# A change to a kernel

A Trainium2 kernel in Tile. Each change is traced through the code before it is run; then its result is given, and at the end why.

## The inputs

From the reference program:

~~~python
D_MODEL = 1024
BATCH = 1
SEQ = 1024
DEPTH = 1
N_MEM = 256
MIX_WIDTH = D_MODEL
ML_HEADS = 4
ML_WIDTH = MIX_WIDTH // 2
ML_HEAD_DIM = ML_WIDTH // ML_HEADS
ML_CHUNK = 64
ML_CONV = 4
SWA_HEAD_DIM = 64
SWA_WIDTH = MIX_WIDTH - ML_WIDTH
SWA_HEADS = SWA_WIDTH // SWA_HEAD_DIM
SWA_KV_HEADS = SWA_HEADS // 4
SWA_GROUP = SWA_HEADS // SWA_KV_HEADS
SWA_KV_WIDTH = SWA_KV_HEADS * SWA_HEAD_DIM
WINDOW = 128
BLOCK = 128
REL_BUCKETS = 32
REL_MAX_DIST = 128
XA_HEADS = 4
XA_HEAD_DIM = D_MODEL // XA_HEADS
D_FF = 256 * ((8 * D_MODEL // 3 + 255) // 256)
FFN_CONV = 3
ALPHA = (2.0 * DEPTH) ** 0.25
BETA = (8.0 * DEPTH) ** -0.25
EPS = 1e-5
IN_SPLITS = (2 * ML_WIDTH, 3 * ML_WIDTH, 4 * ML_WIDTH, 4 * ML_WIDTH + ML_HEADS, 4 * ML_WIDTH + 2 * ML_HEADS, 4 * ML_WIDTH + 2 * ML_HEADS + SWA_WIDTH, 4 * ML_WIDTH + 2 * ML_HEADS + SWA_WIDTH + SWA_KV_WIDTH)
N_IN = IN_SPLITS[-1] + SWA_KV_WIDTH
kernel_name = "hybrid_mlstm_swa_deepnorm_block"
f32 = jnp.float32
def setup_inputs(seed: int = 0) -> dict:
    key = jax.random.key(seed)
    ks = jax.random.split(key, 24)
    nrm = lambda k, shape, s: jax.random.normal(k, shape, f32) * s
    L = DEPTH
    return {
        'x': nrm(ks[0], (BATCH, SEQ, D_MODEL), 1.0),
        'mem': nrm(ks[1], (BATCH, N_MEM, D_MODEL), 1.0),
        'rel_bias': nrm(ks[2], (REL_BUCKETS, SWA_HEADS), 0.5),
        'w_in': nrm(ks[3], (L, D_MODEL, N_IN), D_MODEL ** -0.5),
        'ml_conv_w': nrm(ks[4], (L, ML_CONV, 2 * ML_WIDTH), ML_CONV ** -0.5),
        'ml_conv_b': nrm(ks[5], (L, 2 * ML_WIDTH), 0.02),
        'ml_i_bias': nrm(ks[6], (L, ML_HEADS), 0.1),
        'ml_f_bias': jnp.linspace(3.0, 6.0, ML_HEADS, dtype=f32)[None, :] + nrm(ks[7], (L, ML_HEADS), 0.1),
        'ml_norm_g': 1.0 + nrm(ks[8], (L, ML_WIDTH), 0.05),
        'swa_sinks': nrm(ks[9], (L, SWA_HEADS), 0.5),
        'w_out': nrm(ks[10], (L, MIX_WIDTH, D_MODEL), BETA * MIX_WIDTH ** -0.5),
        'ln1_g': 1.0 + nrm(ks[11], (L, D_MODEL), 0.05),
        'ln1_b': nrm(ks[12], (L, D_MODEL), 0.02),
        'xa_wq': nrm(ks[13], (L, D_MODEL, D_MODEL), D_MODEL ** -0.5),
        'xa_wkv': nrm(ks[14], (L, D_MODEL, 2 * D_MODEL), D_MODEL ** -0.5),
        'xa_wo': nrm(ks[15], (L, D_MODEL, D_MODEL), BETA * D_MODEL ** -0.5),
        'ln2_g': 1.0 + nrm(ks[16], (L, D_MODEL), 0.05),
        'ln2_b': nrm(ks[17], (L, D_MODEL), 0.02),
        'ffn_w_up': nrm(ks[18], (L, D_MODEL, 2 * D_FF), D_MODEL ** -0.5),
        'ffn_conv_w': nrm(ks[19], (L, FFN_CONV, 2 * D_FF), FFN_CONV ** -0.5),
        'ffn_conv_b': nrm(ks[20], (L, 2 * D_FF), 0.02),
        'ffn_w_down': nrm(ks[21], (L, D_FF, D_MODEL), BETA * D_FF ** -0.5),
        'ln3_g': 1.0 + nrm(ks[22], (L, D_MODEL), 0.05),
        'ln3_b': nrm(ks[23], (L, D_MODEL), 0.02),
    }
def setup_inputs(seed=0):
    import zlib
    import numpy as np
    out = dict(_drawn_inputs(seed))
    spreads = {}
    factors = {'ml_conv_b': 8.0,
     'ml_i_bias': 64.0,
     'ml_norm_g': 6.074,
     'swa_sinks': 23.755,
     'ln1_b': 2.748,
     'ln2_b': 2.716,
     'ffn_conv_b': 6.418,
     'ln3_b': 2.912,
     'rel_bias': 3.546}
    for name, (base, spread) in spreads.items():
        noise = np.random.default_rng([zlib.crc32(name.encode()), seed]).standard_normal(out[name].shape)
        drawn = base * np.exp(spread * noise) if base else spread * noise
        out[name] = __import__('jax').numpy.asarray(drawn.astype(out[name].dtype))
    for name, factor in factors.items():
        out[name] = (out[name] * factor).astype(out[name].dtype)
    return out
~~~

## The kernel

This version passes the check below. Parts that the changes do not touch are left out, as marked.

~~~python
from contextlib import ExitStack
import concourse.bass as bass
import concourse.tile as tile
from concourse import mybir
from concourse._compat import with_exitstack
F32 = mybir.dt.float32
F32R = mybir.dt.float32r
BF16 = mybir.dt.bfloat16
AF = mybir.ActivationFunctionType
ALU = mybir.AluOpType
AX = mybir.AxisListType.X
PSUM = bass.MemoryType.PSUM
P = 128
S = 1024
D = 1024
KT = 8
NM = 256
DFF = 2816
NFT = DFF // P
ALPHA = 2.0 ** 0.25
EPS = 1e-5
NEG = -1.0e30
@with_exitstack
def decoder_layer_kernel(ctx, tc, t, out):
    nc = tc.nc
    MUL, ADD, SUB, MAX, MIN = ALU.mult, ALU.add, ALU.subtract, ALU.max, ALU.min
    const = ctx.enter_context(tc.tile_pool(name="const", bufs=1))
    ctx.enter_context(tc.manual_schedule())
    wp = ctx.enter_context(tc.tile_pool(name="wp", bufs=3))
    act = ctx.enter_context(tc.tile_pool(name="act", bufs=4))
    resp = ctx.enter_context(tc.tile_pool(name="resp", bufs=8))
    sm = ctx.enter_context(tc.tile_pool(name="sm", bufs=4))
    mx = ctx.enter_context(tc.tile_pool(name="mx", bufs=4, space=PSUM))
    stP = ctx
    mo = stP.enter_context(tc.tile_pool(name="mo", bufs=4, space=PSUM))
    eps_c = const.tile([P, 1], F32, name="eps_c")
    nc.vector.memset(eps_c, EPS)
    warm = const.tile([P, 1], F32, name="warm")
    nc.scalar.activation(warm, eps_c, AF.Exp)
    clock = [0.0]
    side = []
    def also(gen, first=0.0):
        side.append([gen, clock[0] + first])
        return side[-1]
    def step_of(task):
        try:
            task[1] = clock[0] + next(task[0])
        except StopIteration:
            side.remove(task)
    def tick(us):
        clock[0] += us
        for task in list(side):
            if clock[0] >= task[1]:
                step_of(task)
    def drain(*tasks):
        tasks = tasks or side
        while any(task in side for task in tasks):
            for task in list(tasks):
                if task in side:
                    step_of(task)
    def then(*gens):
        for g in gens:
            yield from g
    def hi_lo(hi, lo, src):
        nc.scalar.copy(hi, src)
        nc.vector.tensor_tensor(lo, in0=src, in1=hi.bitcast(F32), op=SUB)
    cols = lambda *p: [(p + (j,), "w") for j in range(4)]
# ... lines 68 to 80 left out
    def dram(i):
        ap = t[plan[i][0][0]]
        for j in plan[i][0][1:]:
            ap = ap[j]
        return ap
    def load(n):
        while nraw[0] <= min(n, len(plan) - 1):
            r = nraw[0]
            pool = pools.get(plan[r][1], pools["w"])[0]
            raw = pool.tile([P, 1024], F32, tag="raw", name="raw")
# ... lines 91 to 99 left out
    def stage(n):
        while nsplit[0] <= min(n, len(plan) - 1):
# ... lines 102 to 106 left out
            hi = ph.tile([P, 1024], F32R, tag=th, name=th)
            lo = pl.tile([P, 1024], F32R, tag=tl, name=tl)
            hi, lo = hi[:, :w], lo[:, :w]
            for c in (slice(0, w // 2), slice(w // 2, w)) if i == 0 else (slice(0, w),):
                nc.scalar.copy(hi[:, c], raw[:, c])
            nc.vector.tensor_tensor(lo, in0=raw, in1=hi.bitcast(F32), op=SUB)
            if len(shape) == 3:
# ... lines 114 to 116 left out
    def weights(*key, ahead=1):
        i = used[0]
        assert plan[i][0] == key, (plan[i], key)
        used[0] += 1
        stage(i + ahead)
        return ready.pop(i)
    def mm3(ps, ahi, alo, bhi, blo, start, stop, more=False):
        nc.tensor.matmul(ps, lhsT=ahi, rhs=bhi, start=start, stop=False, skip_group_check=more)
        nc.tensor.matmul(ps, lhsT=ahi, rhs=blo, start=False, stop=False, skip_group_check=more)
        nc.tensor.matmul(ps, lhsT=alo, rhs=bhi, start=False, stop=stop, skip_group_check=more)
    class Split:
        def __init__(self, pool, tag):
            self.t = [[pool.tile([P, 4, 512], F32R, tag=tag, name=f"a{tag}") for _ in range(2)] for _ in range(2)]
        def hi(self, k, c=slice(None)):
            return self.t[k // 4][0][:, k % 4, c]
        def lo(self, k, c=slice(None)):
            return self.t[k // 4][1][:, k % 4, c]
    class Pair:
        def __init__(self, hi, lo):
            self.h, self.l = hi, lo
        def hi(self, k, c=slice(None)):
            return self.h[:, k, c]
        def lo(self, k, c=slice(None)):
            return self.l[:, k, c]
    def proj_cm(ps, key, x, us=0.65):
        whi, wlo = weights(*key, ahead=2)
        for k in range(KT):
            mm3(ps, whi[:, k, :], wlo[:, k, :], x.hi(k), x.lo(k), k == 0, k == KT - 1)
            tick(us)
    def mm_tiles(n):
        return [mo.tile([P, 512], F32, tag="mo", name="ps") for _ in range(n)]
    def proj_tm(key, x, n, done, nt=4, before=None):
# ... lines 149 to 152 left out
        for j, tts in ((0, a), (1, a), (0, b), (1, b), (2, a), (2, b), (3, a), (3, b)):
            if before:
                before(j, tts is a)
            if j not in ws:
                ws[j] = weights(*key, j, ahead=2 if j != 1 else 0)
            elif (j, tts) == (1, b):
                stage(used[0] + 1)
            for tt in tts:
# ... lines 161 to 168 left out
    def norm_steps(y, ln, last=0, nb=0.6, na=1.3, st=None):
        if st is None:
            st = sm.tile([P, 2, 6], F32, tag="st", name="st")
            for i in range(2):
                nc.vector.bn_stats(st[:, i, :], y[:, i * 512:(i + 1) * 512])
        mv = sm.tile([P, 2], F32, tag="mv", name="mv")
        nc.vector.bn_aggr(mv, st.rearrange("p a b -> p (a b)"))
        rs = sm.tile([P, 2], F32, tag="rs", name="rs")
        nc.gpsimd.tensor_tensor(rs[:, 1:2], in0=mv[:, 1:2], in1=eps_c, op=ADD)
        nc.gpsimd.tensor_tensor(rs[:, 0:1], in0=rs[:, 1:2], in1=mhalf[:, 0:1], op=ALU.pow)
        if last:
            for i in range(2):
                v = slice(i * 512, (i + 1) * 512)
                nc.vector.scalar_tensor_tensor(y[:, v], in0=y[:, v], scalar=mv[:, 0:1], in1=ln[:, 0, v], op0=SUB, op1=MUL)
            for i in range(2):
                v = slice(i * 512, (i + 1) * 512)
                nc.vector.scalar_tensor_tensor(y[:, v], in0=y[:, v], scalar=rs[:, 0:1], in1=ln[:, 1, v], op0=MUL, op1=ADD)
                nc.sync.dma_start(out[7 * P:8 * P, v], y[:, v])
        else:
            nm = sm.tile([P, 1], F32, tag="lnm", name="lnm")
            nc.vector.tensor_scalar(nm, mv[:, 0:1], -1.0, None, MUL)
            yield nb
            nc.scalar.activation(y, y, AF.Identity, bias=nm, scale=1.0)
            yield na
            nc.vector.scalar_tensor_tensor(y, in0=y, scalar=rs[:, 0:1], in1=ln[:, 0, :], op0=MUL, op1=MUL)
            nc.gpsimd.tensor_tensor(y, in0=y, in1=ln[:, 1, :], op=ADD)
    def channel_step(y, dst, tt, jj):
        ps = mx.tile([P, 512], F32, tag="mx", name="tps")
        for k in range(4):
            kk = jj * 4 + k
            nc.tensor.transpose(ps[:, k * P:(k + 1) * P], y[:, kk * P:(kk + 1) * P], ident)
        d = (slice(None), slice(None), slice(tt * P, (tt + 1) * P))
        hi_lo(dst.t[jj][0][d], dst.t[jj][1][d], ps.rearrange("p (k c) -> p k c", k=4))
    def channels(tiles, dst, us):
        for tt in range(4):
            for jj in range(2):
                channel_step(tiles[tt], dst, tt, jj)
                yield us
    def mixed(h, dst, us, first=0):
        for tt in range(first, 4):
            channel_step(h_tiles[4 * h + tt], dst, tt, 0)
            yield us
        for g in range(4):
            hi_lo(dst.hi(4 + g), dst.lo(4 + g), swT[h][g // 2][:, g % 2])
            yield us
    def norms(h, ln, us, keep=None):
        for tt in range(4):
            yield from norm_steps(y_t[4 * h + tt], ln)
            if keep is not None:
                nc.gpsimd.dma_start(keep[4 * h + tt], y_t[4 * h + tt])
            yield us - 1.3 - 0.6
    def load_ln(i):
        ln = wp.tile([P, 2, D], F32, tag="ln", name="ln", bufs=1)
        nc.sync.dma_start(ln, t[f"ln{i}"])
        return ln
    stA = ExitStack()
    ca = stA.enter_context(tc.tile_pool(name="ca", bufs=1))
    da = stA.enter_context(tc.tile_pool(name="da", bufs=1))
    ta = stA.enter_context(tc.tile_pool(name="ta", bufs=2))
    dr = stA.enter_context(tc.tile_pool(name="dr", bufs=1, space=bass.MemoryType.DRAM))
    maskb = ca.tile([P, 4, P], BF16, name="maskb")
    nc.vector.memset(maskb, 0.0)
    idle = mx.tile([P, 512], F32, tag="mx", name="idle")
    for _ in range(11):
        nc.tensor.matmul(idle, lhsT=maskb[:, 0, :], rhs=maskb, start=True, stop=True)
    kk = [da.tile([P, 5 * P], F32R, name=f"kk{i}") for i in range(2)]
    klo = [da.tile([P, 5 * P], F32R, name=f"klo{i}") for i in range(2)]
    swv = [da.tile([P, 5, P], F32R, name=f"swv{i}") for i in range(2)]
    halo = da.tile([P, 8, 3], F32, name="halo")
    gat = da.tile([P, 2, 4, 2, 16], F32, name="gat")
    mcol = da.tile([P, 3], F32, name="mcol")
    Cst = da.tile([P, 4, 129], F32, name="Cst")
# ... lines 241 to 244 left out
    def x_raws():
        return [resp.tile([P, 2, 512], F32, tag="res", name="xraw") for j in range(4)]
    def split_x(x, rs, j):
        d = (slice(None), slice(2 * (j % 2), 2 * (j % 2) + 2), slice(None))
        hi_lo(x.t[j // 2][0][d], x.t[j // 2][1][d], rs[j])
    def new_h(h):
        for a in range(2):
            two = resp.tile([P, 2, 512], F32, tag="res", name="ht")
            for b in range(2):
                h_tiles[4 * h + 2 * a + b] = two[:, b, :]
        swT[h] = [resp.tile([P, 2, 512], F32, tag="res", name="swT") for a in range(2)]
    def sw_put(swq, i, ps):
        ks = slice(P, 5 * P)
        for v in range(2):
            a, b = slice(v * 64, v * 64 + 64), slice(64 - v * 64, 128 - v * 64)
            if i < 4:
                nc.scalar.mul(swq[v][a, i, :], ps[a, :], 0.125)
                nc.vector.scalar_tensor_tensor(swq[v][b, i, :], in0=ps[a, :], scalar=0.125,
                                               in1=swq[v][a, i, :].bitcast(F32), op0=MUL, op1=SUB)
            else:
                nc.scalar.copy(kk[v][a, ks], ps[a, :])
                nc.scalar.copy(kk[v][b, ks], ps[a, :])
                nc.vector.tensor_tensor(klo[v][a, ks], in0=ps[a, :], in1=kk[v][a, ks].bitcast(F32), op=SUB)
    def sw_proj(h, x):
        swq = [da.tile([P, 4, 512], F32R, tag=f"swq{v}", name="swq") for v in range(2)]
        if h == 1:
            for z in (*kk, *klo):
                nc.vector.tensor_copy(z[:, 0:P], z[:, 4 * P:5 * P].bitcast(F32))
        for i in (4, 0, 1, 2, 3):
            ps = mm_tiles(1)[0]
            proj_cm(ps, ("w_cm", i), x)
            sw_put(swq, i, ps)
        return swq
    def ta_put(h, tt, ps):
        va = da.tile([P, 4, 129], F32, tag="va", name="va", bufs=5)
        nc.gpsimd.memset(va[:, :, 128:129], 1.0)
        va_t[4 * h + tt] = va
        nc.scalar.copy(va[:, 0, 0:128], ps[:, 0:128])
        hi_lo(swv[0][:, tt + 1, :], swv[1][:, tt + 1, :], ps[:, 128:256])
        for d in range(2):
            nc.vector.tensor_copy(gat[:, :, tt, d, 0:4], ps[:, 256:264].rearrange("p (a b) -> p a b", a=2))
    def tm_a(h, x):
        for z in swv:
            nc.vector.tensor_copy(z[:, 0, :], z[:, 4, :].bitcast(F32))
        proj_tm(("w_ta",), x, 264, lambda tt, ps: ta_put(h, tt, ps))
    def ta_first():
# ... lines 291 to 294 left out
        def fetch(j):
            if j:
                load(j)
            else:
                raw = wp.tile([P, 1024], F32, tag="raw", name="raw")
                raws[0] = (raw[:, :528], (P, 2, 264))
                nraw[0] = 1
            for q in range(2):
                if j == 0:
                    nc.sync.dma_start(raw[:, 264 * q:264 * q + 264], t["w_ta"][0, :, q])
                nc.sync.dma_start(rs[j][:, q], t["xT"][0, j, :, q])
        def split(j):
            stage(j)
            ws.append(weights("w_ta", j, ahead=0))
            for q in range(2):
                hi_lo(x.hi(2 * j + q), x.lo(2 * j + q), rs[j][:, q])
# ... lines 311 to 327 left out
        for tt in range(4):
            ta_put(0, tt, pss[tt])
        return x
    def tm_v(h, x, before=None):
        def done(tt, ps):
            nc.scalar.copy(va_t[4 * h + tt][:, 1:4, 0:128], ps[:, 0:384].rearrange("p (a b) -> p a b", a=3))
        proj_tm(("w_tv",), x, 384, done, before=before)
    def tm_o(h, x, before=None, after=None):
        def done(tt, ps):
            if tt == 2 and after:
                after()
            og = h_tiles[4 * h + tt]
            nc.scalar.activation(og, ps, AF.Tanh, scale=0.5)
            nc.vector.scalar_tensor_tensor(og, in0=og, scalar=1.0, in1=g2, op0=ADD, op1=MUL)
        proj_tm(("w_to",), x, 512, done, before=before)
    def qk_steps(i, ps, dst):
        xc = ta.tile([P, 515], F32, tag="xc", name="xc", bufs=1)
        nc.gpsimd.tensor_copy(xc[:, 0:3], halo[:, i, :])
        nc.scalar.copy(xc[:, 3:515], ps)
        nc.gpsimd.tensor_copy(halo[:, i, :], xc[:, 512:515])
        cv = ta.tile([P, 512], F32, tag="cv", name="cv", bufs=1)
# ... lines 349 to 356 left out
        th = ta.tile([P, 512], F32, tag="th", name="th", bufs=1)
# ... lines 358 to 360 left out
    def qk_proj(h, x):
        qk = [da.tile([P, 4, 512], F32, tag=f"qk{i}", name="qk") for i in range(2)]
        for i in range(8):
            ps = mm_tiles(1)[0]
            proj_cm(ps, ("w_cm", 5 + i), x)
            also(qk_steps(i, ps, qk[i // 4][:, i % 4, :]))
            tick(0)
        return qk
    def swa_logits(h, tt, p, swq):
        kb = 1 if 4 * h + tt == 0 else 0
        kv = p // 2
        lg = mx.tile([P, 2, 256], F32, tag="mx", name="lg")
        lv = lg[:, :, kb * P:]
        for b in range(2):
            g, ts_, ks = (2 * p + b) % 4, slice(tt * P, (tt + 1) * P), slice((tt + kb) * P, (tt + 2) * P)
            nc.tensor.matmul(lv[:, b, :], lhsT=swq[kv][:, g, ts_], rhs=kk[kv][:, ks], start=True, stop=False)
            nc.tensor.matmul(lv[:, b, :], lhsT=swq[kv][:, g, ts_], rhs=klo[kv][:, ks], start=False, stop=True)
        L = ta.tile([P, 2, 257], F32, tag="L", name="L", bufs=3)
        nc.gpsimd.tensor_copy(L[:, :, 256], nsnk[:, 2 * p:2 * p + 2])
        nm = sm.tile([P, 2], F32, tag="nm", name="nm")
        sums = sm.tile([P, 2], F32, tag="ssum", name="ssum")
# ... lines 382 to 387 left out
    def swa_exp(h, tt, p, kb, L, nm, sums):
        for b in range(2):
            Lv = L[:, b, kb * P:257]
            nc.scalar.activation(Lv, Lv, AF.Exp, bias=nm[:, b:b + 1], scale=-1.0, accum_out=sums[:, b:b + 1])
    def swa_norm(h, tt, p, kb, L, nm, sums):
        nc.vector.reciprocal(sums, sums)
        for b in range(2):
            Lv = L[:, b, kb * P:256]
            if b < 0:
                nc.scalar.mul(Lv, Lv, sums[:, b:b + 1])
            else:
                nc.vector.tensor_scalar(Lv, Lv, sums[:, b:b + 1], None, MUL)
        return h, tt, p, kb, L
    def swa_turn(h, tt, p, kb, L):
        tp = mx.tile([P, 2, 2, P], F32, tag="mx", name="tp")
        for m in range(kb, 2):
            for b in range(2):
                nc.tensor.transpose(tp[:, m, b, :], L[:, b, m * P:(m + 1) * P], ident)
        pt = [ta.tile([P, 2, 256], F32R, tag=f"pt{v}", name="pt", bufs=2) for v in range(2)]
        tv = tp.rearrange("p m a b -> p m (a b)")
        hi_lo(pt[0][:, kb:, :], pt[1][:, kb:, :], tv[:, kb:, :])
        return h, tt, p, kb, pt
    def swa_values(h, tt, p, kb, pt):
        pv = mx.tile([P, 2, P], F32, tag="mx", name="pv")
        pf = pv.rearrange("p a b -> p (a b)")
        for m in range(kb, 2):
            cc = tt + m
            mm3(pf, swv[0][:, cc, :], swv[1][:, cc, :], pt[0][:, m, :], pt[1][:, m, :], m == kb, m == 1)
        r = slice(64 * (p // 2), 64 * (p // 2) + 64)
        nc.scalar.copy(swT[h][p % 2][r, :, tt * P:(tt + 1) * P], pv[r])
    def swa(h, swq, us):
        items = [(h, tt, p) for tt in range(4) for p in (0, 2, 1, 3)]
        lg, turned = [], []
        for n in range(len(items) + 4):
            if len(turned) == 2 or n == len(items) + 3:
                swa_values(*turned.pop(0))
            if n > 1 and lg:
                turned.append(swa_turn(*lg.pop(0)[:5]))
            if n >= len(items):
# ... lines 427 to 434 left out
    KC = 0.25 * (P ** -0.5)
    def gates(h, res, us):
        ips = mx.tile([P, 512], F32, tag="mx", name="ips")
        nc.tensor.transpose(ips[:, 0:P], gat[:, 0].rearrange("p a b c -> p (a b c)"), ident)
        nc.tensor.transpose(ips[:, P:2 * P], gat[:, 1].rearrange("p a b c -> p (a b c)"), ident)
        it = ta.tile([P, P], F32, tag="g_i", name="it", bufs=1)
        ft = ta.tile([P, P], F32, tag="g_f", name="ft", bufs=1)
        nc.scalar.activation(it, ips[:, 0:P], AF.Identity, bias=gb[:, 0:1])
        nc.scalar.activation(ft, ips[:, P:2 * P], AF.Identity, bias=gb[:, 1:2])
        e = ta.tile([P, P], F32, tag="g_e", name="e", bufs=1)
# ... lines 445 to 449 left out
        bc = ta.tile([P, P], F32, tag="g_b", name="bc", bufs=1)
        nc.vector.tensor_tensor_scan(bc, one_r, ft, 0.0, MUL, ADD)
        R = ta.tile([P, 4, P], F32, tag="g_R", name="R", bufs=1)
        nc.vector.tensor_tensor(R[:, 0, :], in0=it, in1=bc, op=SUB)
        cm = ta.tile([P, P], F32, tag="g_m", name="cm", bufs=1)
# ... lines 455 to 469 left out
        cps = mx.tile([P, 512], F32, tag="mx", name="cps")
        for q in range(4):
            nc.tensor.transpose(cps[:, q * P:(q + 1) * P], R[:, q, :], ident)
        col = ta.tile([P, 4, 4, 4], F32, tag="g_c", name="col", bufs=2)
# ... lines 474 to 476 left out
        for n, src in enumerate((cm, R[:, 1, :])):
            bd = ta.tile([P, 4, P], F32, tag="qw", name="bd", bufs=1)
            nc.vector.tensor_tensor(bd, in0=src.unsqueeze(1).to_broadcast([P, 4, P]),
                                    in1=delta[:, n, :].unsqueeze(2).to_broadcast([P, 4, P]), op=MUL)
            bs = ta.tile([P, 4, P], F32R, tag=f"bs{n}", name="bs", bufs=1)
            yield 1.3
            nc.scalar.copy(bs, bd)
            yield 1.3
            nc.vector.scalar_tensor_tensor(bs, in0=bs.bitcast(F32), scalar=delta[:, 2, 0:1], in1=bd,
                                           op0=MUL, op1=ADD)
            res.append(bs)
    def mlstm(h, qk, res, us):
        q, k = qk
        for tt in range(4):
# ... lines 491 to 494 left out
            bps = mx.tile([P, 4, P], F32, tag="mx", name="bps")
            nc.tensor.matmul(bps, lhsT=identb, rhs=maskb, start=True, stop=False)
            nc.tensor.matmul(bps, lhsT=selr[:, tt, :], rhs=bds[0], start=False, stop=True)
            E_ = ta.tile([P, 4, P], F32, tag="E", name="E_", bufs=1)
            for hd in range(4):
                nc.scalar.activation(E_[:, hd, :], bps[:, hd, :], AF.Exp, bias=col[:, 0, tt, hd:hd + 1], scale=1.0)
            sps = mx.tile([P, 4, P], F32, tag="mx", name="sps")
            for hd in range(4):
                nc.tensor.matmul(sps[:, hd, :], lhsT=k[:, hd, cs], rhs=q[:, hd, cs], start=True, stop=True)
            wps = mx.tile([P, 4, P], F32, tag="mx", name="wps")
            nc.tensor.matmul(wps, lhsT=selr[:, tt, :], rhs=bds[1], start=True, stop=True)
            qw = ta.tile([P, 4, P], F32, tag="qw", name="qw", bufs=1)
            nc.vector.tensor_tensor(qw, in0=wps, in1=q[:, :, cs], op=MUL)
            dec = sm.tile([P, 4], F32, tag="dec", name="dec")
            nc.vector.tensor_copy(dec, wps[:, :, 127])
            kps = mx.tile([P, 4, P], F32, tag="mx", name="kps")
            for hd in range(4):
                nc.tensor.transpose(kps[:, hd, :], k[:, hd, cs], ident)
            kw = ta.tile([P, 4, P], F32, tag="kw", name="kw", bufs=1)
# ... lines 514 to 516 left out
            hn = ta.tile([P, 4, P], F32, tag="hn", name="hn", bufs=1)
            nvs = []
            for a in range(2):
                np_ = mx.tile([P, 512], F32, tag="mx", name="np_")
                nv = np_[:, 0:258].rearrange("p (a b) -> p a b", a=2)
                for b in range(2):
                    hd = 2 * a + b
                    nc.tensor.matmul(nv[:, b, :], lhsT=qw[:, hd, :], rhs=Cst[:, hd, :], start=True, stop=False)
                    nc.tensor.matmul(nv[:, b, :], lhsT=E_[:, hd, :], rhs=va[:, hd, :], start=False, stop=True)
                nvs.append(nv)
            kvs = []
            for a in range(2) if c < 7 else ():
                kvp = mx.tile([P, 512], F32, tag="mx", name="kvp")
                kvv = kvp[:, 0:258].rearrange("p (a b) -> p a b", a=2)
                for b in range(2):
                    hd = 2 * a + b
                    nc.tensor.matmul(kvv[:, b, :], lhsT=kw[:, hd, :], rhs=va[:, hd, :], start=True, stop=True)
                kvs.append(kvv)
            dn = sm.tile([P, 4], F32, tag="dn", name="dn")
            st = sm.tile([P, 4, 6], F32, tag="mst", name="mst")
            mv = sm.tile([P, 4, 2], F32, tag="mmv", name="mmv")
# ... lines 538 to 545 left out
            d2 = sm.tile([P, 4], F32, tag="d2", name="d2")
# ... lines 547 to 560 left out
    def load_res(h):
        for tt in range(4):
            c = 4 * h + tt
            y_t[c] = resp.tile([P, D], F32, tag="res", name="y")
            nc.sync.dma_start(y_t[c], t["x"][c * P:(c + 1) * P, :])
    def add_res(h, tt, ch, ps):
        yv = y_t[4 * h + tt][:, ch * 512:(ch + 1) * 512]
        nc.vector.scalar_tensor_tensor(yv, in0=yv, scalar=ALPHA, in1=ps, op0=MUL, op1=ADD)
    def out_cols(h, wname, x, ch, before=None):
        proj_tm((wname, ch), x, 512, lambda tt, ps: add_res(h, tt, ch, ps), before=before)
    ident = const.tile([P, P], F32, name="ident")
    nc.gpsimd.dma_start(ident, t["ident"])
    mhalf = const.tile([P, 4], F32, name="mhalf")
    nc.gpsimd.memset(mhalf, -0.5)
    rb = ta.tile([33, 8], F32, tag="rb", name="rb", bufs=1)
    nc.gpsimd.memset(rb, 1.0)
    nc.gpsimd.dma_start(rb[0:32, :], t["rel_bias"])
    oh = ta.tile([33, 384], F32, tag="xc", name="oh", bufs=1)
    nc.gpsimd.dma_start(oh, t["onehot"])
    gb = ca.tile([P, 2], F32, name="gb")
    nc.gpsimd.dma_start(gb, t["gate_b"])
    mlc = ca.tile([P, 8, 5], F32, name="mlc")
    nc.gpsimd.dma_start(mlc, t["ml_conv"])
    nsnk = ca.tile([P, 8], F32, name="nsnk")
    nc.gpsimd.dma_start(nsnk, t["sinks"])
    delta = ca.tile([P, 3, 4], F32, name="delta")
    nc.gpsimd.dma_start(delta, t["delta"])
    g2 = ca.tile([P, 512], F32, name="g2")
    selr = ca.tile([P, 4, P], F32R, name="selr")
# ... lines 590 to 594 left out
    one_r = ca.tile([P, P], F32, name="one_r")
    nc.gpsimd.memset(one_r, 1.0)
    identb = ca.tile([P, P], BF16, name="identb")
# ... lines 598 to 600 left out
    btab = wp.tile([P, 8, 256], F32, tag="ln", name="btab", bufs=1)
    def bias_table():
        ups = mx.tile([P, 512], F32, tag="mx", name="ups")
        nc.tensor.matmul(ups[0:8, 0:384], lhsT=rb, rhs=oh, start=True, stop=True)
        ubs = ta.tile([8, 384], F32, tag="th", name="ubs", bufs=1)
        nc.scalar.copy(ubs, ups[0:8, 0:384])
        us_ = dr.tile([8, 384], F32, name="us")
        nc.gpsimd.dma_start(us_, ubs)
        ud = dr.tile([P, 8, 384], F32, name="ud")
# ... lines 610 to 614 left out
        selw = ta.tile([P, 512], F32, tag="kw", name="selw", bufs=1)
        nc.gpsimd.dma_start(selw, t["sel"])
        nc.gpsimd.dma_start(g2, t["norm_g"])
        yield 8.0
        nc.scalar.copy(selr, selw)
        nc.gpsimd.tensor_scalar(g2, g2, 0.5, None, MUL)
    also(bias_table(), 10.8)
# ... lines 622 to 633 left out
    def turn_x(j, first):
        if (j, first) == (2, True):
            x1.append(Split(act, "A"))
            for i in range(2):
                split_x(x1[0], rs1, i)
    def turn_rest():
        for i in range(2, 4):
            split_x(x1[0], rs1, i)
    tm_o(0, x, before=turn_x, after=turn_rest)
    drain()
    x = x1[0]
    also(mlstm(0, qk, gt0, 6.25))
    new_h(1)
    swq = sw_proj(1, x)
    tm_o(1, x)
    drain()
    tm_a(1, x)
    also(gates(1, gt1, 2.7))
# ... lines 652 to 654 left out
    def turn_h(j, first):
        if (j, first) == (2, True):
            hT.append(Split(act, "A"))
            hT.append(also(mixed(0, hT[0], 1.9)))
    tm_v(1, x, before=turn_h)
    hT, task = hT
    load_res(0)
    also(mlstm(1, qk, gt1, 3.35), 3.0)
    out_cols(0, "w_out", hT, 0, before=lambda j, first: drain(task) if (j, first) == (2, True) else None)
    drain(s1)
    mraw = wp.tile([P, KT, NM], F32, tag="ln", name="mraw", bufs=1)
    nc.sync.dma_start(mraw, t["memT"])
    out_cols(0, "w_out", hT, 1)
    drain()
    stA.close()
    low = ctx.enter_context(tc.tile_pool(name="low", bufs=3))
    pools["y"] = (wp, (wp, "wlo"), (low, "gr"))
    pools["z"] = (wp, (low, "gr"), (low, "gr"))
    fconv = low.tile([P, 2 * NFT, 4], F32, name="fconv", bufs=1)
    low.tile([P, 120], F32, name="pad", bufs=1)
    act2 = ctx.enter_context(tc.tile_pool(name="act2", bufs=8))
    spill = ctx.enter_context(tc.tile_pool(name="spill", bufs=1, space=bass.MemoryType.DRAM))
    nc.sync.dma_start(fconv, t["fconv"])
    stB = ExitStack()
    wm = stB.enter_context(tc.tile_pool(name="wm", bufs=2))
    pools["m"] = (wm, (wm, "whi"), (wm, "wlo"))
    def b_pair(shape, name):
        return Pair(*[act2.tile(shape, F32R, tag="B", name=name) for _ in range(2)])
# ... lines 683 to 691 left out
    for ch in range(2):
        def put(m, ps):
            ns = slice(ch * 512, (ch + 1) * 512)
            hi_lo(Vt.h[:, m, ns], Vt.l[:, m, ns], ps)
        proj_tm(("wv", ch), mem, 512, put, nt=2)
        if ch == 0:
            ln = load_ln(1)
    drain()
    load_res(1)
    x1T = Split(act, "A")
    also(then(norms(0, ln, 5.5), channels(y_t[0:4], x1T, 1.6)), 1.0)
    for ch in range(2):
        out_cols(1, "w_out", hT, ch)
    drain()
    Kt = b_pair([P, KT, NM], "Kt")
    for i in range(0, KT, 2):
        pss = mm_tiles(2)
        for d in range(2):
            proj_cm(pss[d][:, 0:NM], ("wk", i + d), mem, 0.33)
            hi_lo(Kt.h[:, i + d, :], Kt.l[:, i + d, :], pss[d][:, 0:NM])
    drain()
    stB.close()
    tb = stB.enter_context(tc.tile_pool(name="tb", bufs=1))
    also(norms(1, ln, 8.0), 2.0)
    def attend(hd, q2, oT, us):
        pT = tb.tile([P, 2, 2, 512], F32R, tag="pT", name="pT")
        prs = []
        for t2 in range(2):
            lg = mx.tile([P, 2, NM], F32, tag="mx", name="xl")
# ... lines 721 to 725 left out
            nm = sm.tile([P, 2], F32, tag="xnm", name="xnm")
            nc.vector.tensor_reduce(nm, lg, axis=AX, op=MAX, negate=True)
            nc.vector.tensor_scalar(nm, nm, 0.0625, None, MUL)
            pr = tb.tile([P, 2, NM], F32, tag="pr", name="pr", bufs=2)
            su = sm.tile([P, 2], F32, tag="xsu", name="xsu")
            for a in range(2):
                nc.scalar.activation(pr[:, a, :], lg[:, a, :], AF.Exp, bias=nm[:, a:a + 1], scale=0.0625,
                                     accum_out=su[:, a:a + 1])
            prs.append(pr)
            yield 0.65
            nc.vector.reciprocal(su, su)
            for a in range(2):
                nc.vector.tensor_scalar(pr[:, a, :], pr[:, a, :], su[:, a:a + 1], None, MUL)
            yield us - 0.65
        for t2 in range(2):
            tp = mx.tile([P, 2, 2, P], F32, tag="mx", name="xtp")
            for m in range(2):
                for a in range(2):
                    nc.tensor.transpose(tp[:, m, a, :], prs[t2][:, a, m * P:(m + 1) * P], ident)
            cs = slice(t2 * 256, t2 * 256 + 256)
            hi_lo(pT[:, 0, :, cs], pT[:, 1, :, cs], tp.rearrange("p m a b -> p m (a b)"))
            yield us
        for d in range(2):
            kt = 2 * hd + d
            vs = slice(kt * P, (kt + 1) * P)
            ps = mx.tile([P, 512], F32, tag="mx", name="xo")
            for m in range(2):
                mm3(ps, Vt.hi(m, vs), Vt.lo(m, vs), pT[:, 0, m, :], pT[:, 1, m, :], m == 0, m == 1)
            hi_lo(oT.hi(kt), oT.lo(kt), ps)
            yield us
    def queries(xT):
        oT = Split(act2, "B")
        for hd in range(4):
            q2 = []
            for d in range(2):
                ps = mm_tiles(1)[0]
                proj_cm(ps, ("wq", 2 * hd + d), xT)
                q = tb.tile([P, 2, 512], F32R, tag="q2", name="q2", bufs=3)
                hi_lo(q[:, 0, :], q[:, 1, :], ps)
                q2.append(q)
            also(attend(hd, q2, oT, 2.0), 0.7)
        return oT
    def settle(j, first):
        if (j, first) == (3, True):
            drain()
    oT = queries(x1T)
    out_cols(0, "wo", oT, 0, before=settle)
    ln = load_ln(2)
    x1T = Split(act, "A")
    also(channels(y_t[4:8], x1T, 1.6))
    out_cols(0, "wo", oT, 1)
    drain()
    x2d = [spill.tile([P, D], F32, name="x2d") for _ in range(8)]
    also(norms(0, ln, 8.0, x2d), 1.0)
    oT = queries(x1T)
    out_cols(1, "wo", oT, 0, before=settle)
    drain()
    stB.close()
    xt = ctx.enter_context(tc.tile_pool(name="xt", bufs=4, reuse_waits="tile"))
    def parts(pool, tag, bufs):
        return [pool.tile([P, 4, 512], F32R, tag=tag, name="xc", bufs=bufs) for _ in range(2)]
    x0 = Split(act, "A")
    B11, B21 = x0.t
    B22, T1 = parts(act2, "B", 8), parts(act2, "B", 8)
    T2, T3 = parts(xt, "T", 4), parts(xt, "T", 4)
    T4 = []
    also(channels(y_t[0:4], x0, 1.5))
    def turn(src, dst, tt, us=0.8):
        while opened[0] == 2:
            yield 0.3
        opened[0] += 1
        ps = mx.tile([P, 512], F32, tag="mx", name="tps")
        for k in range(4):
            nc.tensor.transpose(ps[:, k * P:(k + 1) * P], src[:, k * P:(k + 1) * P], ident)
        c = slice(tt * P, (tt + 1) * P)
        pv = ps.rearrange("p (k c) -> p k c", k=4)
        yield us
        nc.scalar.copy(dst[0][:, :, c], pv)
        yield us
        nc.vector.tensor_tensor(dst[1][:, :, c], in0=pv, in1=dst[0][:, :, c].bitcast(F32), op=SUB)
        opened[0] -= 1
    K1, K2 = slice(0, 512), slice(512, 1024)
    def sub(dst, x, y, eng=nc.vector):
        eng.tensor_tensor(dst, in0=x, in1=y, op=SUB)
    def column_steps(tt):
        ya, yb = y_t[tt], y_t[4 + tt]
        yield from norm_steps(yb, ln, 0, 2.15, 2.6)
        sub(ya[:, K1], yb[:, K1], ya[:, K1], nc.gpsimd)
        yield 3.4
        nc.sync.dma_start(x2d[4 + tt], yb)
        yield from turn(yb[:, K2], B22, tt)
        sub(yb[:, K1], yb[:, K1], yb[:, K2], nc.gpsimd)
        yield 0.5
        yield from turn(ya[:, K1], T1, tt)
        sub(yb[:, K2], yb[:, K2], ya[:, K1], nc.gpsimd)
        yield 1.5
        yield from turn(yb[:, K1], T3, tt)
        sub(ya[:, K2], ya[:, K2], yb[:, K2], nc.gpsimd)
        yield from turn(yb[:, K2], T2, tt)
        turned.append(tt)
    def last_cols():
        pss = mm_tiles(4)
        ws = []
        for tt in range(4):
            for j in range(4):
                if tt == 0:
                    ws.append(weights("wo", 1, j, ahead=2 if j < 2 else 0))
                if (tt, j) == (1, 0):
                    up_loads(-1)
                for kk in range(2):
                    k, c = 2 * j + kk, slice(tt * P, (tt + 1) * P)
                    mm3(pss[tt], oT.hi(k, c), oT.lo(k, c), ws[j][0][:, kk, :], ws[j][1][:, kk, :], k == 0, k == KT - 1)
                    tick(0.68)
                if (tt, j) in ((3, 0), (3, 1), (3, 2)):
                    next(slots)
            add_res(1, tt, 1, pss[tt])
            columns.append(also(column_steps(tt)))
            tick(0)
    NB = 4
    seq = []
    for i in range(NB):
        seq += [("P1", i), ("P2", i)]
    for i in range(NFT):
        seq += [("P1", i)] if i >= NB else [("P5", i), ("P6", i)] if i == 0 else [("P6", i)]
        if i:
            seq += [("P4", i - 1), ("P3", i - 1)]
        seq += [("P2", i), ("P6", i)] if i >= NB else []
        seq += [("P5", i), ("P7", i)] if i else [("P7", i)]
    seq += [("P4", NFT - 1), ("P3", NFT - 1)]
    where = {s: n for n, s in enumerate(seq)}
    ad = [spill.tile([P, S], F32, name="ad") for _ in range(NFT)]
    blocks, nblk = {}, [0]
    vraw, graw, sums, pairs = {}, {}, {}, {}
    def up_load(d, pool, tag, i, n):
        raw = pool.tile([P, 1024], F32, tag=tag, name="raw")
        nc.sync.dma_start(raw.rearrange("p (a b) -> p a b", a=KT), t["w_up"][n])
        d[i] = raw
    loads = [(where["P1", i] - 4, i, True) for i in range(NB)]
    for i in range(NFT):
        n = (where["P1", i] if i >= NB else min(where["P5", i], where["P6", i])) - 4
        loads += [(n, i, "v"), (n, i, "g")]
    nload = [0]
    def up_loads(n):
        while nload[0] < len(loads) and loads[nload[0]][0] <= n:
            _, i, kind = loads[nload[0]]
            if kind == "g":
                up_load(graw, low, "gr", i, 2 * i)
            else:
                up_load(vraw, wp, "raw", i, 2 * i + 1)
            nload[0] += 1
    def sums_of(p, i):
        if p == "P6":
            s = sums["P6", i] = wp.tile([P, 2, 512], F32, tag="wlo", name="ws")
            sub(s[:, 0], graw[i][:, K1], vraw[i][:, K1])
            nc.vector.tensor_tensor(s[:, 1], in0=graw[i][:, K2], in1=s[:, 0], op=ADD)
        elif p == "P5":
            s = sums["P5", i] = wp.tile([P, 2, 512], F32, tag="wlo", name="ws")
            nc.vector.tensor_tensor(s[:, 0], in0=graw[i][:, K1], in1=graw[i][:, K2], op=ADD)
        elif p == "P3":
            sub(sums["P5", i][:, 1], vraw[i][:, K2], sums["P6", i][:, 1])
    def block(p, i):
        if p in ("P1", "P2"):
            return vraw[i][:, K1 if p == "P1" else K2]
        if p == "P4":
            return graw[i][:, K2]
        return sums["P6" if p in "P7 P6" else "P5", i][:, 1 if p in "P6 P3" else 0]
    upper = []
    def block_hi(p, i):
        n = where[p, i]
        if n < 3 or n >= 2 * NB and p in ("P1", "P2"):
            w = wp.tile([P, 2, 512], F32R, tag="whi", name="blk")
        else:
            if not upper:
                upper.extend(act2.tile([P, 4, 512], F32R, tag="B", name="blk2") for _ in range(2))
            m = nblk[0] % 4
            w = upper[m // 2][:, 2 * (m % 2):2 * (m % 2) + 2]
            nblk[0] += 1
        src = block(p, i)
        nc.scalar.copy(w[:, 0], src)
        blocks[p, i] = (w, src)
    def block_lo(p, i):
        w, src = blocks[p, i]
        sub(w[:, 1], src, w[:, 0].bitcast(F32))
    def slot_steps():
        for n in range(-3, len(seq)):
            up_loads(n + 5)
            if n + 4 < len(seq):
                sums_of(*seq[n + 4])
            if 0 <= n + 3 < len(seq):
                block_hi(*seq[n + 3])
            if 0 <= n + 2 < len(seq):
                block_lo(*seq[n + 2])
            yield n
    slots = slot_steps()
    turned, columns, opened = [], [], [0]
    last_cols()
    def bank(pool, tag):
        return pool.tile([P, 512], F32, tag=tag, name="upp")
    def product(p, i, ps, x, start):
        w = blocks.pop((p, i))[0]
        for k in range(4):
            c = slice(k * P, (k + 1) * P)
            mm3(ps, w[:, 0, c], w[:, 1, c], x[0][:, k], x[1][:, k], start and k == 0, k == 3, True)
            tick(0.68)
    def add(dst, ps, y):
        nc.vector.tensor_tensor(dst, in0=ps, in1=y, op=ADD)
    def wide():
        return resp.tile([P, S], F32, tag="res", name="uc")
    def taps(u, x, i):
        nc.scalar.activation(u, x, AF.Identity, bias=fconv[:, i, 3:4], scale=fconv[:, i, 2:3])
        yield 2.0
        for d in (1, 2):
            nc.vector.scalar_tensor_tensor(u[:, d:S], in0=x[:, 0:S - d], scalar=fconv[:, i, 2 - d:3 - d],
                                           in1=u[:, d:S], op0=MUL, op1=ADD)
    def gated_steps(i, st):
        ug = wide()
        yield from taps(ug, st["c2"], 2 * i)
        uv = wide()
        yield 2.7
        nc.scalar.activation(ug, ug, AF.Gelu_apprx_tanh)
        yield from taps(uv, st["c1"], 2 * i + 1)
        yield 2.7
        nc.vector.tensor_tensor(ug, in0=ug, in1=uv, op=MUL)
        nc.gpsimd.dma_start(ad[i], ug)
    def run_slot(p, i):
        st = pairs.setdefault(i, {})
        early = i < NB
        if p == "P1":
            st["b"] = bank(mo, "mo")
            product(p, i, st["b"], B11, True)
            if early:
                drain(columns[i])
            st["c1"] = wide()
            nc.scalar.copy(st["c1"][:, K2 if early else K1], st["b"])
        elif p == "P2":
            ps = st["b"] if early else bank(mo, "mo")
            product(p, i, ps, B21, not early)
            if early:
                nc.scalar.copy(st["c1"][:, K1], ps)
            else:
                add(st["c1"][:, K1], ps, st["c1"][:, K1])
        elif p == "P6":
            if early:
                st["b"] = bank(mo, "mo")
            product(p, i, st["b"], T2, early)
            if early:
                add(park[:, i % 2, K1], st["b"], st["c1"][:, K2])
            else:
                nc.scalar.copy(st["c1"][:, K2], st["b"])
        elif p == "P5":
            st["c"] = bank(mx, "mx")
            product(p, i, st["c"], T1, True)
        elif p == "P7":
            product(p, i, st["b"], T3, False)
            st["c2"] = wide()
            if early:
                add(st["c2"][:, K2], st["b"], st["c1"][:, K2])
            else:
                nc.scalar.copy(st["c2"][:, K2], st["b"])
            add(st["c2"][:, K2], st["c"], st["c2"][:, K2])
        elif p == "P4":
            product(p, i, st["b"], T4, False)
            if early:
                add(st["c2"][:, K1], st["b"], st["c1"][:, K2])
            else:
                nc.scalar.copy(st["c2"][:, K1], st["b"])
        elif p == "P3":
            product(p, i, st["c"], B22, False)
            add(st["c1"][:, K2], st["c"], park[:, i % 2, K1] if early else st["c1"][:, K2])
            also(gated_steps(i, st), 0.7)
            del pairs[i]
    def last_turns():
        for tt in range(4):
            while tt not in turned:
                yield 0.7
            yield from turn(y_t[tt][:, K2], T4, tt)
            yield 0.5
    order = [(h, j) for h in range(2) for j in range(NFT)]
    draw, dsp = {}, {}
    nd = [0, 0]
    def down_load(n):
        while nd[0] <= min(n, len(order) - 1):
            h, j = order[nd[0]]
            d = wp.tile([P, 1024], F32, tag="raw", name="raw")
            nc.sync.dma_start(d, t["w_down"][j])
            a = low.tile([P, 512], F32, tag="gr", name="araw")
            nc.sync.dma_start(a, ad[j][:, 512 * h:512 * h + 512])
            draw[h, j] = (d, a)
            nd[0] += 1
    def down_split(n):
        while nd[1] <= min(n, len(order) - 1):
            m = nd[1]
            down_load(m + 1)
            d, a = draw.pop(order[m])
            if m == 0:
                w = [wp.tile([P, 1024], F32R, tag="whi", name="dw") for _ in range(2)]
            else:
                w = act2.tile([P, 2, 1024], F32R, tag="B", name="dw")
                w = [w[:, 0], w[:, 1]]
            if m % 2 == 0:
                gated[0] = xt.tile([P, 4, 512], F32R, tag="T", name="ag")
            g = gated[0][:, 2 * (m % 2):2 * (m % 2) + 2]
            hi_lo(g[:, 0], g[:, 1], a)
            hi_lo(*w, d)
            dsp[order[m]] = (g, w)
            nd[1] += 1
    gated = [None]
    def down_mm(ps, h, j, tt, ch, first, last, cols=None):
        g, w = dsp[h, j]
        c = slice(tt * P, (tt + 1) * P)
        v = cols or slice(512 * ch, 512 * ch + 512)
        mm3(ps, g[:, 0, c], g[:, 1, c], w[0][:, v], w[1][:, v], first, last, (h, tt, ch) == (1, 3, 1))
        tick(0.68 if cols is None else 0.34)
    def last_norm(c):
        yield from norm_steps(y_t[c], ln, 0, 0.95, 2.35)
        nc.sync.dma_start(out[c * P:(c + 1) * P, :], y_t[c])
    def res_load(h):
        for tt in range(4):
            c = 4 * h + tt
            y_t[c] = resp.tile([P, D], F32, tag="res", name="y")
            nc.sync.dma_start(y_t[c], x2d[c])
    LAST = 5
    banks = {}
    def open_banks(h, tt):
        pool, tag = (mo, "mo") if tt % 2 == 0 else (mx, "mx")
        for ch in range(2):
            banks[h, tt, ch] = bank(pool, tag)
    def tile_mm(h, j, tts):
        for tt in tts:
            if (h, tt, 0) not in banks:
                open_banks(h, tt)
            for ch in range(2):
                down_mm(banks[h, tt, ch], h, j, tt, ch, j == 0, j == NFT - 1)
    for n, (p, i) in enumerate(seq[:-2]):
        next(slots)
        if n == 0:
            T4 += parts(act2, "B", 8)
            turns = also(last_turns(), 1.0)
        if (p, i) == ("P5", 0):
            drain(*columns)
        if (p, i) == ("P4", 0):
            drain(turns)
        if (p, i) == ("P6", 0):
            park = wp.tile([P, 2, D], F32, tag="ln", name="park", bufs=1)
        run_slot(p, i)
        if i == NFT - 1 and p in ("P6", "P5", "P7"):
            down_split({"P6": 0, "P5": 1, "P7": 2}[p])
    tile_mm(0, 0, (0, 1))
    ln = load_ln(3)
    for j, s in enumerate(seq[-2:], 1):
        next(slots, None)
        run_slot(*s)
        down_split(j + 2)
        tile_mm(0, j, (0, 1))
    drain()
    for j in range(3):
        tile_mm(0, j, (2, 3))
    res_load(0)
    for h in range(2):
        for j in range(0 if h else 3, NFT - LAST):
            down_split(22 * h + j + 2)
            if h and j == 4:
                res_load(1)
            tile_mm(h, j, range(4))
        for tt in range(4):
            c = 4 * h + tt
            final = h == 1 and tt == 3
            st = sm.tile([P, 3, 6], F32, tag="st3", name="st", bufs=1) if final else None
            for j in range(NFT - LAST, NFT):
                if tt == 0:
                    down_split(22 * h + j + 2)
                for ch in range(2):
                    if not final:
                        down_mm(banks[h, tt, ch], h, j, tt, ch, False, j == NFT - 1)
            if final:
                for ch, b in ((1, 0), (0, None), (1, 1)):
                    v = slice(512 * ch, 512 * ch + 512) if b is None else slice(512 + 256 * b, 768 + 256 * b)
                    ps = banks[h, tt, ch][:, slice(0, 512) if b is None else slice(256 * b, 256 * b + 256)]
                    for j in range(NFT - LAST, NFT):
                        down_mm(ps, h, j, tt, ch, False, j == NFT - 1, v)
                    yv = y_t[c][:, v]
                    nc.vector.scalar_tensor_tensor(yv, in0=yv, scalar=ALPHA, in1=ps, op0=MUL, op1=ADD)
                    nc.vector.bn_stats(st[:, ch + (b or 0), :], yv)
                drain()
                drain(also(norm_steps(y_t[c], ln, 1, st=st)))
            else:
                for ch in range(2):
                    add_res(h, tt, ch, banks[h, tt, ch])
                also(last_norm(c))
                tick(0)
_OUT = ((1024, 1024), "float32")
def _layout(inp):
    import numpy as np
    a = {k: np.asarray(v) for k, v in inp.items()}
    def cm(w):
        n = w.shape[1] // 128
        return w.reshape(8, 128, n, 128).transpose(2, 1, 0, 3)
    def tm(w):
        return w.reshape(4, 2, 128, w.shape[1]).transpose(0, 2, 1, 3)
    def tm2(w):
        return np.stack([tm(w[:, :512]), tm(w[:, 512:])])
    def rows(v):
        return np.broadcast_to(v, (128, v.shape[-1]))
    r = {}
    x = a["x"][0]
    r["x"] = x
    r["xT"] = x.T.reshape(4, 2, 128, 2, 512).transpose(3, 0, 2, 1, 4)
    r["memT"] = a["mem"][0].T.reshape(8, 128, 256).transpose(1, 0, 2)
    w = a["w_in"][0]
    sq = w[:, 2056:2568].reshape(1024, 2, 4, 64).transpose(0, 2, 1, 3).reshape(1024, 512)
    r["w_cm"] = np.concatenate([cm(sq), cm(w[:, 2568:2696]), cm(w[:, 0:1024])])
    r["w_ta"] = tm(np.concatenate([w[:, 1024:1152], w[:, 2696:2824], w[:, 2048:2056]], axis=1))
    r["w_tv"] = tm(w[:, 1152:1536])
    r["w_to"] = tm(w[:, 1536:2048])
    r["ml_conv"] = np.concatenate([a["ml_conv_w"][0], a["ml_conv_b"]]).reshape(5, 8, 128).transpose(2, 1, 0)
    gb = np.zeros((4, 2, 16, 2), np.float32)
    gb[:, :, 0:4, 0] = a["ml_i_bias"][0]
    gb[:, :, 0:4, 1] = a["ml_f_bias"][0]
    r["gate_b"] = gb.reshape(128, 2)
# ... lines 1145 to 1175 left out
    large = 16 + (np.log(nf / np.float32(16)) / np.float32(np.log(8.0)) * np.float32(16)).astype(np.int32)
    bucket = np.where(n < 16, n, np.minimum(large, 31))
    valid = (dist >= 0) & (dist < 128)
    oh = np.zeros((33, 384), np.float32)
# ... lines 1180 to 1183 left out
def kernel(**inputs):
# ... lines 1185 to 1190 left out
    for name, a in arrays.items():
        feed[f"in_{name}"] = a
        t[name] = nc.dram_tensor(f"in_{name}", a.shape, mybir.dt.from_np(a.dtype), kind="ExternalInput").ap()
    out = nc.dram_tensor("out_0", _OUT[0], F32, kind="ExternalOutput").ap()
# ... lines 1195 to 1199 left out
~~~

## The check

Each version is built for the chip and then run in the instruction-level simulator with its race detector on. The run must end, and the outputs must be finite and agree with the reference within bounds. A version can fail by a data race, a semaphore race, a deadlock, NaN or inf, wrong values, a read of memory that it has not written, or a refusal by the build. The simulator fills memory that was never written with NaN and refuses most reads of bytes that still belong to an earlier tile. Tile gives a tile its slot at its first write; tiles of one tag take their slots in the order in which the code first writes them, while other ready work may be reordered; a deadlock over slots is found when the kernel is built. The race detector takes semaphore waits and drains, with what follows from them, as order. Queue order serves between TensorE's matmuls and transposes, except in the row-tile case below; on another engine it does not order a compute instruction's write after an earlier compute instruction's read, whatever the distance. It also counts as data races, when nothing orders them, two engines on one PSUM bank and 32-partition quadrant, reads included; two matmuls from different row tiles of one tiling mode into one bank and quadrant; and two Pool instructions in which different Q7 cores both read or both write the same 16 partitions, the cores being counted from each operand's start partition. A wait on an engine's compute instruction covers its earlier compute instructions. Most reads of SBUF or PSUM bytes last written under another tensor's name are refused, padding included.

## Change 1, to the kernel above

~~~diff
--- before.py
+++ after.py
@@ -810,8 +810,8 @@
     def column_steps(tt):
         ya, yb = y_t[tt], y_t[4 + tt]
         yield from norm_steps(yb, ln, 0, 2.15, 2.6)
-        sub(ya[:, K1], yb[:, K1], ya[:, K1], nc.gpsimd)
         yield 3.4
+        sub(ya[:, K1], yb[:, K1], ya[:, K1])
         nc.sync.dma_start(x2d[4 + tt], yb)
         yield from turn(yb[:, K2], B22, tt)
         sub(yb[:, K1], yb[:, K1], yb[:, K2], nc.gpsimd)
@@ -842,15 +842,12 @@
             columns.append(also(column_steps(tt)))
             tick(0)
     NB = 4
-    seq = []
-    for i in range(NB):
-        seq += [("P1", i), ("P2", i)]
-    for i in range(NFT):
-        seq += [("P1", i)] if i >= NB else [("P5", i), ("P6", i)] if i == 0 else [("P6", i)]
-        if i:
-            seq += [("P4", i - 1), ("P3", i - 1)]
+    seq = [(p, i) for i in (0, 1) for p in ("P1", "P2")] + [("P1", 2), ("P1", 3), ("P2", 2)]
+    seq += [("P5", 0), ("P6", 0), ("P2", 3), ("P7", 0), ("P6", 1), ("P4", 0), ("P3", 0), ("P5", 1), ("P7", 1)]
+    for i in range(2, NFT):
+        seq += [("P6" if i < NB else "P1", i), ("P4", i - 1), ("P3", i - 1)]
         seq += [("P2", i), ("P6", i)] if i >= NB else []
-        seq += [("P5", i), ("P7", i)] if i else [("P7", i)]
+        seq += [("P5", i), ("P7", i)]
     seq += [("P4", NFT - 1), ("P3", NFT - 1)]
     where = {s: n for n, s in enumerate(seq)}
     ad = [spill.tile([P, S], F32, name="ad") for _ in range(NFT)]
@@ -860,7 +857,7 @@
         raw = pool.tile([P, 1024], F32, tag=tag, name="raw")
         nc.sync.dma_start(raw.rearrange("p (a b) -> p a b", a=KT), t["w_up"][n])
         d[i] = raw
-    loads = [(where["P1", i] - 4, i, True) for i in range(NB)]
+    loads = [(min(where["P1", i], 2 * i) - 4, i, True) for i in range(NB)]
     for i in range(NFT):
         n = (where["P1", i] if i >= NB else min(where["P5", i], where["P6", i])) - 4
         loads += [(n, i, "v"), (n, i, "g")]
@@ -892,7 +889,7 @@
     upper = []
     def block_hi(p, i):
         n = where[p, i]
-        if n < 3 or n >= 2 * NB and p in ("P1", "P2"):
+        if n < 3 or n > 7 and p in ("P1", "P2"):
             w = wp.tile([P, 2, 512], F32R, tag="whi", name="blk")
         else:
             if not upper:
@@ -947,14 +944,25 @@
         yield 2.7
         nc.vector.tensor_tensor(ug, in0=ug, in1=uv, op=MUL)
         nc.gpsimd.dma_start(ad[i], ug)
+    def finish(tt):
+        while columns[tt] in side:
+            for task in columns:
+                if task in side:
+                    step_of(task)
     def run_slot(p, i):
         st = pairs.setdefault(i, {})
-        early = i < NB
-        if p == "P1":
+        early = 2 <= i < NB
+        if p == "P1" and i < 2:
+            st["b"] = bank(mo, "mo")
+            product(p, i, st["b"], B11, True)
+        elif p == "P2" and i < 2:
+            st["a"] = bank(mo, "mo")
+            product(p, i, st["a"], B21, True)
+        elif p == "P1":
             st["b"] = bank(mo, "mo")
             product(p, i, st["b"], B11, True)
             if early:
-                drain(columns[i])
+                finish(i)
             st["c1"] = wide()
             nc.scalar.copy(st["c1"][:, K2 if early else K1], st["b"])
         elif p == "P2":
@@ -1061,6 +1069,12 @@
         if n == 0:
             T4 += parts(act2, "B", 8)
             turns = also(last_turns(), 1.0)
+        if (p, i) in (("P1", 2), ("P1", 3)):
+            finish(i - 2)
+            st = pairs[i - 2]
+            st["c1"] = wide()
+            nc.scalar.copy(st["c1"][:, K1], st["b"])
+            add(st["c1"][:, K1], st["a"], st["c1"][:, K1])
         if (p, i) == ("P5", 0):
             drain(*columns)
         if (p, i) == ("P4", 0):
~~~

### Trace

1. The diff, hunk by hunk.
 - `column_steps`: the `sub` into `ya[:, K1]` moves from Pool to Vector and to after `yield 3.4` (`res` tiles).
 - `seq`: positions 4 to 10 are reordered, so `where` changes.
 - `loads`: the first four thresholds use `min(where["P1", i], 2 * i)`. The v/g thresholds change through `where` (tags `raw` and `gr`, sync queue).
 - `block_hi`: `n >= 2 * NB` becomes `n > 7` (tags `whi` and `B`).
 - `finish(tt)`: new, it steps all columns.
 - `run_slot`: `early` is now i = 2, 3. For i < 2, P1 and P2 each take a `mo` bank.
 - Main loop: before P1,2 and P1,3, `c1` of i-2 is built (`res`, `mo`).

2. Moved `sub`. Both inputs and the output are fp32 SBUF on 128 partitions, all from partition 0, so the op is legal on Vector. `yb[:, K1]` is written by the Pool add in `norm_steps` before it. The T1 turn and `sub(yb[:, K2], yb[:, K2], ya[:, K1], nc.gpsimd)` still come after it. The earlier transposes of `ya` belong to `channels`, and the move only puts the write later. This closes.

3. New `seq`: 0 P1,0; 1 P2,0; 2 P1,1; 3 P2,1; 4 P1,2; 5 P1,3; 6 P2,2; 7 P5,0; 8 P6,0; 9 P2,3; 10 P7,0; 11 P6,1; 12 P4,0; 13 P3,0; 14 P5,1; 15 P7,1; 16 P6,2. The old order had P2,3 at 7, P5,0 at 8 and P6,0 at 9. From 10 on the two agree.

4. `mo` banks, 4 buffers. P1,0, P2,0, P1,1 and P2,1 take four. Before P1,2, `add(st["c1"][:, K1], st["a"], st["c1"][:, K1])` ends the use of bank a of i = 0, so P1,2 has a bank. Before P1,3 bank a of i = 1 ends likewise. Then b0, b1, b2 and b3 are live, and P2,2 and P2,3 end b2 and b3. The count never passes 4.

5. Arithmetic for i < 2. Bank b holds P1 and bank a holds P2, so `c1[:, K1]` is P1+P2. P6 runs with `start` equal to `early`, which is False, so it adds onto P1 as for i >= 4. The PSUM page of the Trainium skill says a matmul without `first_mm` adds where the bit is set, and P1 set it. The rest follows the i >= 4 path, and `park` is used for i = 2 and 3 only. This closes.

6. `finish`: can it spin for ever on `opened[0] == 2`? `last_turns` holds at most one opening, so a column holds the other, and `finish` steps all columns. It ends. `c1` of 0 to 3 is written after finish(0), finish(2), finish(1) and finish(3), each of which ends one `yb`, so four `res` slots serve four tiles.

7. Load thresholds. First four: min(0,0)-4 = -4, then -2, 0, and min(5,6)-4 = 1. For i = 0 the v/g pair has n = min(7, 8)-4 = 3; the old value was min(8, 9)-4 = 4. For i = 1 it is 11-4 = 7, as before.

8. Trips of `slot_steps`, each of which runs `up_loads(n + 5)` first.
 - Before it: `up_loads(-1)` loads vraw[0] and vraw[1].
 - n = -3: `up_loads(2)` loads vraw[2] and vraw[3]; `block_hi(P1,0)`.
 - n = -2: `up_loads(3)` now meets 3 <= 3 and runs `up_load(vraw, wp, "raw", 0, 1)`. Then come `block_hi(P2,0)` and `block_lo(P1,0)`.
 - n = -1: `block_hi(P1,1)`, `block_lo(P2,0)`.
 - n = 0: `block_hi(P2,1)`, `block_lo(P1,1)`.
 - n = 1: `block_lo(P2,1)`.

 In the old code the second load of i = 0 came at n = -1, after `block_hi(P2,0)`.

9. Which tile does `block_hi(P2,0)` read? `up_load` ends with `d[i] = raw`, so at n = -2 the dictionary entry vraw[0] is replaced before `src = block(p, i)`. `block` returns `vraw[i][:, K1 if p == "P1" else K2]`, so the source is the second copy of vraw[0], not the first. The weight bytes would be the same, as both load `t["w_up"][1]`. The question is whether that copy can ever arrive.

10. Slots of tag `raw`: pool `wp` has `bufs=3` and the tile sets none of its own. In first-write order the tiles are v0, v1, v2, v3, v0'.
 - v0, v1 and v2 fill the three slots.
 - v3 takes the slot of v0, which is free after `block_lo(P1,0)`; that is now its last reader.
 - v0' then needs v1, v2 or v3 to end. v1 ends only after `block_lo(P2,1)` at n = 1; v2 and v3 end later still, with P2,2 and P2,3.

11. What those readers wait for. `block_hi(P2,0)` is `nc.scalar.copy(w[:, 0], src)` with src in v0', so it waits for the DMA of v0'. `block_hi(P1,1)` and `block_hi(P2,1)`, which read v1, come later on the Scalar queue, and the ScalarE queue is strict FIFO by the PSUM page of the Trainium skill. `block_lo(P2,0)` on Vector also needs that copy and stands ahead of `block_lo(P1,1)` and `block_lo(P2,1)`.
 The cycle: DMA v0' waits for the release of v1; the release waits for `block_lo(P2,1)`; that waits for `block_hi(P2,1)`; that stands behind `block_hi(P2,0)`; and that waits for DMA v0'.

12. Could reordering break it? The kernel enters `manual_schedule()`. Apart from that, the `whi` tile of P1,1 is first written after that of P2,0, since tiles of one tag are first written in code order. So P1,1 cannot pass, v1 keeps its readers pending, and the cycle stands on every schedule. v2 and v3 offer no way out: the sync queue emits v0' at n = -2, and their blocks come at n >= 1 on the same Scalar queue.

13. Do other repeats share this? vraw[1] is reloaded at n = 2, after `block_hi(P2,1)` at n = 0. vraw[2] is reloaded at n = 7, after P2,2 at n = 3. vraw[3] is reloaded at n = 12, after P2,3 at n = 6. Only i = 0 is caught.

14. Remaining place: `n > 7` equals the old `n >= 8`. P2,3, now at 9, uses `whi`; its three slots hold blocks 0 to 2, long read by step 6. The `wlo` sums of P5,0, P6,0 and P6,1 fill three buffers, and P5,1 follows at n = 10, after P7,0 and P3,0 have used P6,0. Both close.

15. Weighing: the single fault is the load of vraw[0] moved one step too early by P5,0 at position 7. It makes `block_hi(P2,0)` read a tile whose slot depends on later work on the same queues. It is certain, it comes before any main-loop product, and it is a cycle over slots that the build should find. The forecast is a deadlock.

Verdict before the run: it deadlocks (chance of passing: 3 in 100).

### Result

The version deadlocked.

~~~text
DeadlockException: Deadlock detected!
Tile raw_6998 (needed by I-6999, InstDMACopy from kernel.py::858) is waiting for a slot of tag 'raw' (without tag= or offset=, a tile's tag is its name) of pool 'wp' (bufs=3); all of that tag's slots are held by raw_6851, raw_6980, raw_6982.
If the tiles on a line above must be live at the same time, raise bufs= for their tag or give some of them another tag.
  line 1209, in kernel: with tile.TileContext(nc) as tc:
~~~

## Trying a fix

Step 11 found this cycle. raw_6998, written by I-6999 at line 858, is its v0'; holders raw_6851, raw_6980 and raw_6982 fit v1, v2, v3. One repair is to issue that reload only after `block_hi("P2", 0)`; no other repeat is early.

~~~diff
--- before.py
+++ after.py
@@ -860,5 +860,5 @@
     loads = [(min(where["P1", i], 2 * i) - 4, i, True) for i in range(NB)]
     for i in range(NFT):
-        n = (where["P1", i] if i >= NB else min(where["P5", i], where["P6", i])) - 4
+        n = where["P1", i] - 4 if i >= NB else max(min(where["P5", i], where["P6", i]) - 4, where["P2", i] + 3)
         loads += [(n, i, "v"), (n, i, "g")]
     nload = [0]
~~~

The i = 0 threshold becomes max(3, 4) = 4, so the reload moves to trip -1, after `block_hi("P2", 0)`; thresholds 7, 12 and 17 for i = 1 to 3 stay. Its slot then awaits v1, released at trip 1. The new risk is the v1 reload, issued at trip 2 and waiting until trip 4 for v2 while column 3's store queues behind it; nothing before trip 4 appears to need that store. Passing is likely. Chance of passing: 85 in 100.

The patched version passed the check.

The run confirms that threshold 4 for i = 0 clears the cycle and that no second fault was hidden behind it for the check; the patched version was not run on a chip. The patch cures the fault. It keeps the new order and gives up one trip of lead for the vraw[0] and graw[0] loads. The other `max` results equal the old thresholds, so no other place needs mending.

## Why change 1 failed

The rule that decides the case: where a load replaces a dictionary entry, each later lookup reads the new tile, and the slot of that tile must not wait for work queued behind such a reader. The early replacement alone would not have given wrong values here, since both copies hold the same bytes. It follows from `d[i] = raw`, the Scalar order under `manual_schedule()` and the printed rule on slots: P2,0 and P1,1 both use `whi`, and tiles of one tag are first written in code order.

Before the change P5,0 stood at position 8, so the threshold was 4 and the reload came after `block_hi(P2,0)`; `block_lo` uses the saved `src`. The old order gave that protection without stating it; `where["P2", i] + 3` states it.

On a chip. The build stops while the instructions are being ordered, so no program exists and nothing reaches a chip.

The trace in hindsight. The forecast was right and so was the cause. Steps 8 to 11 decided it, and the recounted positions, thresholds and trips in steps 3, 7, 8 and 13 agree with the code. The patched version bears this out: only the thresholds for i = 0 moved.

Step 1 is false where it says "positions 4 to 10 are reordered": P1,2 stays at 4 and P7,0 at 10, so only 5 to 9 change. Step 3's list has this right.

The message settles step 10's slot count, since three other `raw` tiles hold the slots. Step 12's claim for v2 and v3 leans on Scalar order under `manual_schedule()`, whose rules are not printed; the message shows that no way out was found.

To carry over. When a schedule list is reordered and load thresholds are computed from it, recompute each threshold and see which lookups read a reload that overwrites a dictionary entry: it must bring the bytes that they expect, and its slot must not depend on work queued behind the first of them.
